# A change to a kernel

A Trainium2 kernel in raw Bass. Each change is traced through the code before it is run; then its result is given, and at the end why.

## The inputs

From the reference program:

~~~python
D_MODEL = 2048
BATCH = 1
SEQ = 256
DEPTH = 1
ALPHA = (2.0 * DEPTH) ** 0.25
BETA = (8.0 * DEPTH) ** -0.25
LN_EPS = 1e-5
RMS_EPS = 1e-5
SSD_D_INNER = 2 * D_MODEL
SSD_HEAD_DIM = 64
SSD_N_HEADS = SSD_D_INNER // SSD_HEAD_DIM
SSD_N_GROUPS = 8
SSD_HEADS_PER_GROUP = SSD_N_HEADS // SSD_N_GROUPS
SSD_D_STATE = 128
SSD_CONV_W = 4
SSD_CONV_DIM = SSD_D_INNER + 2 * SSD_N_GROUPS * SSD_D_STATE
SSD_CHUNK = 128
GLA_N_HEADS = 4
GLA_D_KEY = D_MODEL // 2
GLA_D_VALUE = D_MODEL
GLA_HEAD_K = GLA_D_KEY // GLA_N_HEADS
GLA_HEAD_V = GLA_D_VALUE // GLA_N_HEADS
GLA_GATE_RANK = 16
GLA_GATE_NORMALIZER = 16.0
GLA_CHUNK = 64
D_FF = 4 * D_MODEL
IN_SPLIT_SIZES = (SSD_D_INNER, SSD_CONV_DIM, SSD_N_HEADS, GLA_D_KEY, GLA_D_KEY, GLA_D_VALUE, GLA_D_VALUE, GLA_GATE_RANK, D_MODEL, D_MODEL)
D_IN_PROJ = SSD_D_INNER + SSD_CONV_DIM + SSD_N_HEADS + 2 * GLA_D_KEY + 2 * GLA_D_VALUE + GLA_GATE_RANK + 2 * D_MODEL
_first_inputs = first_inputs
DEPTH_2 = 2
GRID_W = 64
def setup_inputs(seed=0):
    out = dict(first_inputs(seed))
    for name, value in second_inputs(seed + 1).items():
        if name != "x":
            out[name + "_2"] = value
    return out
def setup_inputs(seed=0):
    import zlib
    import numpy as np
    out = dict(_drawn_inputs(seed))
    spreads = {}
    factors = {'norm_pre_2': 4.485,
     'norm_post_2': 6.879,
     'a_q_norm_2': 8.0,
     'a_k_norm_2': 8.0,
     'b_q_norm_2': 8.0,
     'b_kv_norm_2': 8.0,
     'c_rpb_2': 8.0}
    for name, (base, spread) in spreads.items():
        noise = np.random.default_rng([zlib.crc32(name.encode()), seed]).standard_normal(out[name].shape)
        drawn = base * np.exp(spread * noise) if base else spread * noise
        out[name] = __import__('jax').numpy.asarray(drawn.astype(out[name].dtype))
    for name, factor in factors.items():
        out[name] = (out[name] * factor).astype(out[name].dtype)
    return out
~~~

## The kernel

This version passes the check below. Parts that the changes do not touch are left out, as marked.

~~~python
from contextlib import ExitStack
import numpy as np
import concourse.bass as bass
import concourse.mybir as mybir
F32 = mybir.dt.float32
F32R = mybir.dt.float32r
ALU = mybir.AluOpType
ACT = mybir.ActivationFunctionType
AX = mybir.AxisListType.X
P = 128
S = 256
NT = S // P
# ... lines 13 to 20 left out
DRAIN, STORE = 3, 5
LEAD = 6
SSD_FIRST, SSD_PACE = 54, 26
GLA_PACE = 26
LOWER_FIRST = 8
SSD_IN = 2 * D
SSD_G, SSD_HG, SSD_P, SSD_N = 8, 8, 64, 128
SSD_H = SSD_G * SSD_HG
# ... lines 29 to 34 left out
GLA_H, GLA_K, GLA_V, GLA_C, GLA_R = 4, 256, 512, 64, 16
# ... lines 36 to 40 left out
COL_DT = COL_XBC + SSD_IN + 2 * SSD_G * SSD_N
COL_Q = COL_DT + SSD_H
COL_K = COL_Q + GLA_H * GLA_K
COL_V = COL_K + GLA_H * GLA_K
# ... lines 45 to 74 left out
CH = SSD_HG * SSD_P
HB = SSD_HG // 2
DEC_PARTS = tuple((t, hb) for t in range(NT) for hb in range(2))
SSD_UPPER = 4
# ... lines 79 to 87 left out
SSD_STEP = {"load": 0, "u": 3, "taps": (4, 6, 10, 12), "second": 2, "fourth": 9, "dec": 6, "cb": 8, "z": 12, "x": 14, "y": 18, "off": 21, "out": 25}
# ... lines 89 to 91 left out
GLA_STEP = {"gk": 0, "qk": 3, "cs": 8, "att": 13, "o": 17, "out": 20}
# ... lines 93 to 109 left out
    def __init__(self, nc, ctx, name, values, engines="pe act dve"):
# ... lines 111 to 113 left out
class Block:
    def __init__(self, number, first, weight, x0, kts, n, kind, info, every):
        self.number, self.first, self.weight, self.x0, self.kts, self.n = number, first, weight, x0, kts, n
        self.kind, self.info, self.every = kind, info, every
# ... lines 118 to 120 left out
        self.last = first + self.pieces - 1
        self.order, self.tiles = list(range(self.pieces)), None
        self.before, self.ends, self.flush = [], False, False
# ... lines 124 to 128 left out
    def drain_at(self):
        return min(DRAIN, self.pieces - 1)
# ... lines 131 to 133 left out
def in_turn(blocks):
# ... lines 135 to 138 left out
    last = None
    for b in blocks:
        for q in range(b.pieces):
            name = b.halved.get(q)
            if group and name != last:
                close()
            last = name
# ... lines 146 to 178 left out
def turned_store(dma, to, tile, signal):
    for b in range(S // SQUARE):
        t, part = b * SQUARE // P, slice(b * SQUARE % P, b * SQUARE % P + SQUARE)
        dma(to[:, :, b, :].rearrange("m p f -> p m f"),
            tile[part, t, :].rearrange("p (m f) -> p m f", f=SQUARE)).then_inc(*signal())
# ... lines 184 to 195 left out
def schedule(i):
    blocks, sides = [], []
    def block(weight, x0, kts, n, kind, *info, every=2):
        first = blocks[-1].last + 1 if blocks else 0
        blocks.append(Block(len(blocks), first, weight, x0, kts, n, kind, info, every))
        return blocks[-1]
    def beside(b, name, *info, at=None):
        sides.append((b.first + (b.every - 1 if at is None else at), name, info))
    def edge_of(n, last):
        left = HALVED
        for b in reversed(last):
# ... lines 207 to 211 left out
        sides.append((b.last if b is last[-1] else last[-1].last, "edge", (n,)))
        if n < 3:
            last[-1].turns[last[-1].pieces - 1, 1] = (n, 0)
# ... lines 215 to 217 left out
        for m, at in enumerate(((0, 0), (2, 0), (3, 0), (1, 1), (3, 1), (5, 0), (4, 1))):
            b.turns[at] = (n, m + 1)
    w_in = i["w_in"][0]
    def into(col, every=1):
        return block(weight_at(w_in, col, BLK), 0, KT, BLK, "dram", "proj", col, every=every)
    w_dt, w_gk = weight_at(w_in, COL_DT, SSD_H), weight_at(w_in, COL_GK, GLA_R)
    into(COL_BC).before = [("start",)]
    block(lambda q: w_dt(q) + w_gk(q), 0, KT, SSD_H + GLA_R, "shared_in")
    beside(into(COL_BC + BLK), "shared", at=0)
    for j in range(2, 2 * SSD_G * SSD_N // BLK):
        into(COL_BC + j * BLK)
    for g in range(SSD_G):
# ... lines 230 to 236 left out
    for g in range(SSD_G):
        sides.append((SSD_FIRST + g * SSD_PACE, "ssd", (g,)))
    at = SSD_FIRST + SSD_G * SSD_PACE
    sides.append((at, "gla_begin", ()))
    for h in range(GLA_H):
        sides.append((at + 6 + h * GLA_PACE, "gla", (h,)))
    beside(blocks[-1], "lower", at=0)
# ... lines 244 to 248 left out
    beside(b, "heads_o", at=0)
# ... lines 250 to 275 left out
    for l in range(LAYERS):
        w_in2 = i["w_in_2"][l]
        def into2(col):
            return block(weight_at(w_in2, col, BLK), 0, KT, BLK, "dram", "proj2", col, l, every=1)
# ... lines 280 to 284 left out
        def up_q(col, n):
            block(weight_at(i["b_w_uq_2"][l], col, n), KT + 8, B_QL // P, n, "dram", "latent", col, l, every=1)
        def up_kv(col):
            block(weight_at(i["b_w_ukv_2"][l], col, BLK), KT + 12, B_KVL // P, BLK, "dram", "latent",
# ... lines 289 to 300 left out
        sides.append((begin + 2 * KT // QK + DRAIN, "latents", (l,)))
# ... lines 302 to 314 left out
        edge_of(2 + l, blocks[-2:])
    blocks[-1].ends = True
    sides.sort(key=lambda one: one[0])
    return blocks, sides
def emit(nc, ctx, values, i, out):
    tallies = []
    def tally(name, step=1):
        tallies.append(Tally(nc, ctx, name, values, step))
        return tallies[-1]
    def stage(name, engines="pe act dve"):
# ... lines 325 to 331 left out
    def scratch(name, shape):
        return nc.dram_tensor(name, shape, F32, kind="Internal").ap()
# ... lines 334 to 339 left out
    arena = sb("arena", [P, 14080])
# ... lines 341 to 344 left out
        def __init__(self, at=0):
# ... lines 346 to 356 left out
    before_proj = scratch("proj", [CONV_W - 1 + S, N_IN])
    dram = {
        "proj": before_proj[CONV_W - 1:, :],
# ... lines 360 to 363 left out
    proj, proj2 = rows(dram["proj"]), rows(dram["proj2"])
    gated = rows(scratch("gated", [S, D]))
    heads_y = turned_scratch("heads_y", SSD_G - SSD_UPPER)
    heads_o = turned_scratch("heads_o", GLA_H)
    hidden_by_feature = [turned_scratch(f"hidden{f}", NB - 1) for f in range(FF // D)]
    by_feature = {("proj", COL_BC + j * BLK): None for j in range(2 * SSD_G * SSD_N // BLK)}
    by_feature.update({("proj", COL_Q + j * BLK): None for j in range(2 * GLA_H * GLA_K // BLK)})
    by_feature.update({("proj2", col): None for col in (C2_Q, C2_K)})
    by_feature = {at: turned_scratch(f"{at[0]}_{at[1]}", 1)[0] for at in by_feature}
    skew = scratch("skew", [C_H * DR, GRID, P])
    decays = scratch("decays", [NT * SSD_H, P])
    blocks, sides = schedule(i)
    places = [(b, q) for b in blocks for q in range(b.pieces)]
    landed = [tally(f"raw{n}_landed", 16) for n in range(RAW_RING)]
    split_hi = tally("split_hi")
    split_lo = tally("split_lo")
    summed = tally("summed")
    drain_act = tally("drain_act")
    drain_dve = tally("drain_dve")
    stored = [tally(f"stored{n}", 16) for n in range(2)]
    branch_out = [tally(f"branch{n}_out", 16) for n in range(2)]
    load = [tally(f"load{n}", 16) for n in range(4)]
    half_in = [tally(f"half{n}_in", 16) for n in range(2)]
    gate_in = tally("gate_in", 16)
    hidden_out = [tally(f"hidden{n}_out", 16) for n in range(2)]
    hidden_in = [tally(f"hidden{n}_in", 16) for n in range(2)]
    total_in = tally("total_in", 16)
    columns_in = tally("columns_in", 16)
    bias_in = tally("bias_in", 16)
    post_in = [tally(f"post{j}_in", 16) for j in range(NB)]
    xr_in = [tally(f"xr{j}_in", 16) for j in range(NB)]
    ident_in = tally("ident_in", 16)
    first_in = [tally(f"first{p}_in", 16) for p in range(FINE)]
    second_in = [tally(f"second{p}_in", 16) for p in range(FINE)]
    zeros_out = tally("zeros_out", 16)
    taps_in = [tally(f"taps{n}_in", 16) for n in range(TAP_RING)]
# ... lines 400 to 405 stand in the diff
    shared = stage("shared", "pe act dve pool")
    ssd = stage("ssd")
    turned = stage("turned")
    gla = stage("gla")
    merge = stage("merge")
    total_up = stage("total", "act dve")
    edge = stage("edge")
    tail = tally("tail")
    hidden = stage("hidden", "pe act dve")
    unit = stage("unit")
    post = stage("post", "act dve")
    def both_landed(b):
        return [sent_off(c) for n in range(2) for c in [last_store(b, n)] if c is not None]
    def sent_off(c):
        return (branch_out if c.kind == "ssd_branch" else stored)[c.half][c.number]
    def last_store(b, half):
        done = [c for c in blocks[:b.number + 1] if c.half == half and c.kind in ("dram", "shared_in", "ssd_branch")]
        return done[-1] if done else None
    def store_before(b):
        return last_store(blocks[b.number - 1], b.half) if b.number else None
    def drained_by(b):
        if b.kind == "shared_in":
            return drain_act[b.number]
        return drain_dve[b.number] if b.own is None else edge.dve["sum", b.own, b.info[1], NT - 1]
    start_of = {}
    for b in blocks:
        start_of.setdefault((b.kind, *b.info), b)
    room = Room()
    xin = room(KT, S)
    room = Room()
# ... lines 436 to 450 left out
    xt = room(NT, CH)
# ... lines 452 to 463 left out
    gkw = room(GLA_H, GLA_K)
    g_q, g_k, g_v, g_g = room(GLA_K // P, S), room(GLA_K // P, S), room(NT, GLA_V), room(NT, GLA_V)
    gk = room(NT, GLA_K)
    dk, last = room(2, 2 * NT), room(2, 2 * NT)
# ... lines 468 to 475 left out
    g_o = room(NT, GLA_V)
# ... lines 477 to 540 left out
    def tensor():
# ... lines 542 to 566 left out
        def ssd_shared():
            yield 5
            pe.wait_ge(*ident_in[()])
            pe.wait_ge(*drain_act[start_of["shared_in",].number])
# ... lines 571 to 588 left out
        def ssd_group(g):
            yield SSD_STEP["cb"]
# ... lines 591 to 599 left out
            yield SSD_STEP["y"]
# ... lines 601 to 612 left out
            if g < SSD_UPPER:
                yield SSD_STEP["out"]
                pe.wait_ge(*ssd.dve["out", g])
                for t in range(NT):
                    turn(5 + t, xt[:, t, :]).then_inc(*ssd.pe("out", g, t))
        def gla_head(h):
            yield GLA_STEP["gk"]
            if h == 0:
                pe.wait_ge(*load[2]["low"])
                pe.wait_ge(*ssd.dve["out", SSD_G - 1])
# ... lines 623 to 629 left out
            yield GLA_STEP["cs"]
# ... lines 631 to 636 left out
            yield GLA_STEP["att"]
# ... lines 638 to 653 left out
            yield GLA_STEP["o"]
# ... lines 655 to 685 left out
        def attend(key, at, q_of, k_of, value, probs, pt, gate, rotated=None):
# ... lines 687 to 758 left out
        stages = {"start": at_start, "shared": ssd_shared, "ssd": ssd_group, "lower": nothing,
                  "gla_begin": nothing, "gla": gla_head, "heads_o": nothing, "sum_begins": nothing, "norm_weights": nothing,
                  "edge": nothing, "skew": nothing, "latents": latents, "grouped": grouped,
                  "latent_unit": latent_unit, "neighbour": neighbour, "post_begins": nothing, "hidden": nothing}
        def result(b):
            if b.kind == "gla_branch":
# ... lines 765 to 770 left out
            if b.kind == "hidden" and b.info[1] == NB - 1:
# ... lines 772 to 776 left out
        def factor_ready(b, q, ts):
# ... lines 778 to 783 left out
            if b.kind == "sum" and b.info[1] == 0 and q % 2 == 0:
# ... lines 785 to 793 left out
            if b.kind == "ssd_branch" and b.info[0] == 0:
# ... lines 795 to 799 left out
            if b.kind == "gla_branch" and b.info[0] == 0 and q % 2 == 0:
                pe.wait_ge(*merge.dve["o_lo", 2 * k + 1])
            if b.kind == "dram" and b.info[0] == "latent" and b.info[1] in (0, 2 * BLK) and q == 0:
                pe.wait_ge(*unit.dve["latent_lo", b.info[2], 1 if b.info[1] else 0, 1])
        def stream():
            beside = Beside(stages, sides)
            for b, q, ts in in_turn(blocks):
# ... lines 807 to 811 left out
                if q == 0 and ts[0] == 0:
# ... lines 813 to 815 left out
                    if b.number >= 2:
                        pe.wait_ge(*drained_by(blocks[b.number - 2]))
                if b.kind == "shared_in":
# ... lines 819 to 841 left out
                if b.number and q == b.drain_at and not (blocks[b.number - 1].flush or blocks[b.number - 1].own is not None):
                    result(blocks[b.number - 1])
# ... lines 844 to 850 left out
    def scalar():
        act = nc.scalar
        A = act.activation
        def convert(p):
            b, q = places[p]
# ... lines 856 to 890 left out
        def ssd_shared():
# ... lines 892 to 910 left out
            act.dma_start(decays, flat(t_b)).then_inc(*side_out("decays"))
        def ssd_group(g):
            if g == 0:
                all_stored(start_of["dram", "proj", COL_XBC])
                act.wait_ge(*side_out["decays"])
            else:
                all_stored(start_of["dram", "proj", COL_XBC + g * BLK])
                act.wait_ge(*ssd.pe["off", g - 1])
                act.wait_ge(*ssd.dve["squares", g - 1, 0])
            for c in range(CONV_T):
                block, at = divmod((c * SSD_G + g) * P, BLK)
                act.dma_start(uin[:, c:c + 1, :], turned_rows(by_feature["proj", COL_BC + block * BLK])[
# ... lines 923 to 934 left out
            yield SSD_STEP["second"]
            taps(1)
            yield SSD_STEP["u"]
# ... lines 938 to 945 left out
            yield SSD_STEP["dec"]
            act.wait_ge(*load[2]["ssd", g])
            act.wait_ge(*ssd.dve["gt", g])
            for t in range(NT):
                yield SSD_STEP["dec"] + t
# ... lines 951 to 956 left out
                    act.wait_ge(*ssd.act["lag", g, t, hb])
                    A(some, some, ACT.Exp, scale=-1.0).then_inc(*ssd.act("dec", g, t, hb))
            act.wait_ge(*ssd.dve["tap", g, 0])
            taps(2)
            yield SSD_STEP["cb"]
            act.wait_ge(*ssd.pe["cb", g])
            act.wait_ge(*ssd.dve["cbm", g])
            A(cross, bank[4][:, S:S + P], ACT.Copy).then_inc(*ssd.act("cross", g))
            yield SSD_STEP["fourth"]
            act.wait_ge(*ssd.dve["tap", g, 1])
            taps(3)
            yield SSD_STEP["z"]
            all_stored(start_of["dram", "proj", COL_Z + g * BLK])
            if g:
                act.wait_ge(*ssd.dve["out", g - 1])
            act.dma_start(z, proj[:, :, COL_Z + g * CH:COL_Z + (g + 1) * CH]).then_inc(*load[1]("ssd", g))
            act.dma_start(nw, row_of(i["ssd_norm_w"][0][g * CH:(g + 1) * CH], CH)).then_inc(*load[1]("ssd", g))
            yield SSD_STEP["x"]
            act.wait_ge(*ssd.dve["tap", g, CONV_W - 1])
            for t in range(NT):
                A(xt[:, t, :], xt[:, t, :], ACT.Silu).then_inc(*ssd.act("xt", g, t))
            yield SSD_STEP["y"]
            act.wait_ge(*load[1]["ssd", g])
            for t in range(NT):
                A(z[:, t, :], z[:, t, :], ACT.Silu).then_inc(*ssd.act("z", g, t))
            yield SSD_STEP["off"]
            root_of(ssd, (g,), flat(ysum))
            yield SSD_STEP["out"]
            if g < SSD_UPPER:
# ... lines 986 to 998 stand in the diff
            all_stored(start_of["dram", "proj", COL_GATE])
            gate_of(s_gate, s_grow, 0, 0)
            end = start_of["ssd_branch", 0].first
            for n in range(4):
                for t in range(NT):
                    yield LOWER_FIRST + 3 * n + t
                    m = 2 * n + t
                    act.wait_ge(*turned.dve["turned", m])
                    if t == 0:
                        act.wait_ge(*summed[end - KT // QK + 2 * n + 1])
                    high(7, 4 * n, t).then_inc(*turned.act("hi", m))
                if n + 2 < 4:
                    act.wait_ge(*turned.dve["turned", 2 * n + 1])
                    fetch(n + 2)
# ... lines 1013 to 1019 stand in the diff
            for to, name in ((tri64, "causal64"), (most, "most64"), (least, "least64")):
                act.dma_start(to, i[name]).then_inc(*load[2]("low"))
            act.dma_start(gkw[0:GLA_R, :, :].rearrange("p h k -> p (h k)"), i["gla_gk_w"][0]).then_inc(*load[2]("low"))
            act.dma_start(gkw[GLA_R:GLA_R + 1, :, :].rearrange("p h k -> p (h k)"), i["gla_gk_b"]).then_inc(
                *load[2]("low"))
            act.dma_start(gnw, row_of(i["gla_norm_w"][0], GLA_V)).then_inc(*load[2]("low"))
            yield
        def gla_head(h):
            if h:
                act.wait_ge(*gla.dve["out", h - 1])
                act.wait_ge(*gla.pe["o", h - 1, NT - 1])
            all_stored(start_of["dram", "proj", COL_G])
            for to, at, n in ((g_q, COL_Q, GLA_K), (g_k, COL_K, GLA_K)):
                block, c = divmod(h * n, BLK)
                act.dma_start(to, turned_rows(by_feature["proj", at + block * BLK])[:, c // P:(c + n) // P, :]).then_inc(
                    *load[3]("gla", h))
            act.dma_start(g_v, proj[:, :, COL_V + h * GLA_V:COL_V + (h + 1) * GLA_V]).then_inc(*load[0]("gla", h))
            yield GLA_STEP["gk"]
            act.wait_ge(*gla.dve["abs", h])
            A(flat(e2), flat(e2), ACT.Exp, scale=-1.0).then_inc(*gla.act("exp", h))
            act.wait_ge(*gla.dve["u", h])
            A(flat(gk), flat(e3), ACT.Ln).then_inc(*gla.act("ln", h))
            act.wait_ge(*gla.act.now)
            A(flat(e1), flat(gk), ACT.Exp, scale=-1.0).then_inc(*gla.act("inverse", h))
            yield GLA_STEP["qk"] + 1
            all_stored(start_of["dram", "proj", COL_G + h * BLK])
            act.dma_start(g_g, proj[:, :, COL_G + h * GLA_V:COL_G + (h + 1) * GLA_V]).then_inc(*load[1]("gla", h))
            yield GLA_STEP["cs"]
            act.wait_ge(*gla.dve["last", h])
            A(flat(e1), bank[4][:, :], ACT.Exp).then_inc(*gla.act("e1", h))
            A(flat(e2), bank[4][:, :], ACT.Exp, scale=-1.0).then_inc(*gla.act("e2", h))
            for c in (0, 2, 1):
                for kk in range(2):
                    at = slice(kk * S + c * GLA_C, kk * S + (c + 1) * GLA_C)
                    op = A(flat(e3)[:, at], bank[4][:, at], ACT.Exp, scale=-1.0, bias=last[:, kk, c:c + 1])
                op.then_inc(*gla.act("left", h, (0, 2, 1).index(c)))
                if c == 0:
                    A(flat(dk), flat(last), ACT.Exp).then_inc(*gla.act("dk", h))
            yield GLA_STEP["att"]
            act.wait_ge(*gla.dve["att", h])
            A(att[0:GLA_C, 0:NT, GLA_C:P], bank[4][0:GLA_C, 0:S].rearrange("p (t n) -> p t n", t=NT)[:, :, GLA_C:P],
              ACT.Copy).then_inc(*gla.act("inner", h))
            A(att[:, NT, :], bank[4][:, 2 * P:3 * P], ACT.Copy).then_inc(*gla.act("cross", h))
            yield GLA_STEP["att"] + 1
            act.wait_ge(*load[1]["gla", h])
            for t in range(NT):
                A(g_g[:, t, :], g_g[:, t, :], ACT.Silu).then_inc(*gla.act("g", h, t))
            yield GLA_STEP["o"]
            for t in range(NT):
                act.wait_ge(*gla.pe["o", h, t])
                A(flat(e2), bank[5 + t][:, :], ACT.Square, accum_out=osum[:, t, :]).then_inc(*gla.act("squares", h, t))
# ... lines 1071 to 1081 stand in the diff
                act.dma_start(o_in[:, n, :, :], turned_rows(heads_o[n])).then_inc(*load[n]("heads_o", n))
            begin = start_of["ssd_branch", NB - 1].first
            for n in range(NB):
                for t in range(NT):
                    k = 2 * n + t
                    yield 3 + 3 * n + t
                    act.wait_ge(*merge.dve["o_turned", k])
                    act.wait_ge(*summed[begin + 2 * n + 1])
                    high(4 + k % 4, 4 * n, t).then_inc(*merge.act("o_hi", k))
        def gate_of(gate, grow, j, which):
            at = COL_GATE + which * D + j * BLK
            act.dma_start(gate, proj[:, :, at:at + BLK]).then_inc(*mix_in[which](j))
            act.dma_start(grow, row_of(i["gate_bias"][0, which][j * BLK:(j + 1) * BLK], BLK)).then_inc(
                *mix_in[which](j))
        def sigmoid(gate, which, j):
            for t in range(NT):
                act.wait_ge(*merge.dve["gate", which, j, t])
                A(gate[:, t, :], gate[:, t, :], ACT.Sigmoid).then_inc(*merge.act("gate", which, j, t))
        def others(j):
            if j:
                act.wait_ge(*merge.dve["merged", j - 1, NT - 1])
            all_stored(start_of["ssd_branch", j])
            act.dma_start(other, gated[:, :, j * BLK:(j + 1) * BLK]).then_inc(*other_in(j))
            gate_of(m_gate, m_grow, j, 1)
        def sum_begins(n):
            if n == 0:
                others(0)
                yield
                act.wait_ge(*merge.dve["o_turned", 7])
                for c in range(NB):
# ... lines 1112 to 1202 left out
        def make_skew(l):
# ... lines 1204 to 1209 left out
            act.dma_start(skew, wide(la.edge[0:C_H * DR, :].unsqueeze(1), [C_H * DR, GRID, P])).then_inc(
                *side_out("skew", l))
# ... lines 1212 to 1269 left out
        def fetch_gate(key, gate, col):
            all_stored(start_of["dram", "proj2", col // BLK * BLK if col < C2_CQ else col, key[0]])
            act.dma_start(gate, proj2[:, :, col:col + UW]).then_inc(*gate_in(*key))
        def grouped(l, u):
# ... lines 1274 to 1277 left out
            else:
                act.wait_ge(*unit.pe["latent", l, 0, NT - 1])
                act.wait_ge(*unit.dve["latent_lo", l, 0, NT - 1])
                act.wait_ge(*side_out["skew", l])
            at = C2_AQ + u * UW
            all_stored(start_of["dram", "proj2", C2_AK, l])
            all_stored(start_of["dram", "proj2", at, l])
# ... lines 1285 to 1300 left out
        def latent_unit(l):
# ... lines 1302 to 1304 left out
            lat = rows(dram["latent"])
            for n in range(4):
                all_stored(start_of["dram", "latent", n * BLK, l])
# ... lines 1308 to 1318 left out
        def neighbour(l):
# ... lines 1320 to 1322 left out
            for to, at in ((nu.q, C2_Q), (nu.k, C2_K)):
                all_stored(start_of["dram", "proj2", at, l])
                act.dma_start(to, turned_rows(by_feature["proj2", at])).then_inc(*load[3]("unit", *key))
            all_stored(start_of["dram", "proj2", C2_V, l])
# ... lines 1327 to 1344 left out
        stages = {"start": at_start, "shared": ssd_shared, "ssd": ssd_group, "lower": turned_lower,
                  "gla_begin": gla_begin, "gla": gla_head, "heads_o": turn_heads_o, "sum_begins": sum_begins, "norm_weights": norm_weights,
                  "edge": edge_stage, "skew": make_skew, "latents": latents, "grouped": grouped,
                  "latent_unit": latent_unit, "neighbour": neighbour, "post_begins": post_begins, "hidden": hidden_turned}
        def scaled(b):
            if b.kind == "latent_in" or b.info[0] == "proj2":
# ... lines 1351 to 1353 left out
        def result(b):
            before = store_before(b)
            if b.kind == "shared_in":
                act.wait_ge(*summed[b.last])
# ... lines 1358 to 1360 left out
            if b.kind == "dram":
                act.wait_ge(*summed[b.last])
                if before:
                    act.wait_ge(*sent_off(before))
                    if before.kind == "shared_in":
# ... lines 1366 to 1368 left out
            if b.kind == "latent_in":
                n, l = b.info
                act.wait_ge(*summed[b.last])
# ... lines 1372 to 1375 left out
            if b.kind == "ssd_branch":
                h = b.info[0]
                sigmoid(s_gate, 0, h)
            if b.kind == "gla_branch":
# ... lines 1380 to 1388 left out
            if b.kind == "hidden" and b.info[1] == NB - 1:
# ... lines 1390 to 1401 left out
        def store(b):
            if b.kind == "ssd_branch":
# ... lines 1404 to 1409 left out
        def stream():
            beside = Beside(stages, sides)
            for b in blocks:
# ... lines 1413 to 1415 left out
                for q in range(b.pieces):
# ... lines 1417 to 1419 left out
                    if p + AHEAD < len(places):
                        convert(p + AHEAD)
                    if b.kind == "sum" and b.info[0][0] == "rest" and b.info[1] == 2 + q:
                        squares_of(blocks[b.number - 2])
                    if b.number and q == b.drain_at and not (blocks[b.number - 1].flush or blocks[b.number - 1].own is not None):
                        result(blocks[b.number - 1])
                    if b.number and q == b.store_at and not (blocks[b.number - 1].flush or blocks[b.number - 1].own is not None):
                        store(blocks[b.number - 1])
# ... lines 1428 to 1435 left out
        for t in branch_out + [side_out]:
            act.wait_ge(*t.now)
    def vector():
        dve = nc.vector
        TT, STT, TS = dve.tensor_tensor, dve.scalar_tensor_tensor, dve.tensor_scalar
        def convert(p):
            b, q = places[p]
# ... lines 1443 to 1508 left out
            dve.wait_ge(*shared.act["left"])
            TT(tab[:, DW, :], tab[:, DT, :], alog, ALU.mult).then_inc(*shared.dve("dw"))
        def ssd_group(g):
            if g == 0:
                dve.memset(ut[:, :, 0:CONV_W - 1], 0.0).then_inc(*ssd.dve("zeros"))
                dve.wait_ge(*shared.dve["dw"])
                dve.wait_ge(*shared.act["left"])
            else:
                dve.wait_ge(*ssd.pe["off", g - 1])
                dve.wait_ge(*ssd.dve.now)
                dve.wait_ge(*ssd.act["root", g - 1])
                dve.wait_ge(*ssd.act["dec", g - 1, NT - 1, 1])
            dve.tensor_copy(gt, tab[:, :, g * SSD_HG:(g + 1) * SSD_HG]).then_inc(*ssd.dve("gt", g))
            def conv(tiles):
                for c in tiles:
                    dve.wait_ge(*ssd.act["first", g, c])
                for w in range(1, CONV_W):
                    for c in tiles:
                        if w > 1:
                            dve.wait_ge(*ssd.dve["conv", g, w - 1, c])
                        STT(cv[:, c, :], ut[:, c, w:w + S], cw[:, c, w:w + 1], cv[:, c, :], ALU.mult,
                            ALU.add).then_inc(*ssd.dve("conv", g, w, c))
            def tap(w):
                slot = w % TAP_RING
                u, by = tap_u[:, slot, :, :], wide(tap_w[:, slot, :].unsqueeze(1), [P, NT, CH])
                dve.wait_ge(*taps_in[slot][g, w])
                if w:
                    TT(u, u, by, ALU.mult).then_inc(*ssd.dve("product", g, w))
                    dve.wait_ge(*ssd.dve["product", g, w])
                    dve.wait_ge(*ssd.dve["tap", g, w - 1])
# ... lines 1539 to 1545 stand in the diff
                dve.wait_ge(*ssd.dve["product", g, 0])
                TT(xt, xt, wide(tap_b.unsqueeze(1), [P, NT, CH]), ALU.add).then_inc(*ssd.dve("tap", g, 0))
            yield SSD_STEP["u"] - 1
            dve.wait_ge(*load[3]["ssd", g])
            if g == 0:
                dve.wait_ge(*ssd.dve["zeros"])
            else:
                dve.wait_ge(*ssd.pe["off", g - 1])
            for c in range(CONV_T):
                op = turn(ut[:, c, CONV_W - 1:], uin[:, c, :])
            op.then_inc(*ssd.dve("u", g))
            yield SSD_STEP["u"]
            conv(range(CONV_T))
            for w in (0, 1):
                yield SSD_STEP["taps"][w]
                tap(w)
            yield SSD_STEP["cb"]
            dve.wait_ge(*ssd.pe["cb", g])
            for t in range(NT):
                op = TT(cbm[:, t, :], bank[4][:, t * P:(t + 1) * P], tri, ALU.mult)
            op.then_inc(*ssd.dve("cbm", g))
            dve.wait_ge(*ssd.dve.now)
            for t, hb in DEC_PARTS:
                some = dec[:, t, hb * HB:(hb + 1) * HB, :]
                dve.wait_ge(*ssd.act["dec", g, t, hb])
                TT(some, some, wide(cbm[:, t, :].unsqueeze(1), [P, HB, P]), ALU.mult).then_inc(
                    *ssd.dve("dec", g, t, hb))
            for w in (2, 3):
                yield SSD_STEP["taps"][w]
                tap(w)
            yield SSD_STEP["x"]
            for t in range(NT):
                dve.wait_ge(*ssd.act["xt", g, t])
                TT(by_head(xdt[:, t, :]), by_head(xt[:, t, :]),
                   wide(gt[:, DT + t, :].unsqueeze(2), [P, SSD_HG, SSD_P]), ALU.mult)
            TT(by_head(xw), by_head(xt[:, 0, :]), wide(gt[:, DW, :].unsqueeze(2), [P, SSD_HG, SSD_P]),
               ALU.mult).then_inc(*ssd.dve("xw", g))
            def skip(t):
                yt = xt[:, t, :]
# ... lines 1585 to 1591 left out
            def gated_squares(t):
                yt = xt[:, t, :]
# ... lines 1594 to 1599 left out
            yield SSD_STEP["y"]
            skip(0)
            gated_squares(0)
            yield SSD_STEP["y"] + 1
            skip(1)
            yield SSD_STEP["off"]
# ... lines 1606 to 1608 left out
            dve.wait_ge(*ssd.dve.now)
            TT(xt[:, 1, :], xt[:, 1, :], yo, ALU.add).then_inc(*ssd.dve("both", g))
            dve.wait_ge(*ssd.dve.now)
            gated_squares(1)
            dve.wait_ge(*ssd.dve.now)
            root_of(ssd, (g,), flat(ysum), flat(ysum), CH, 1e-5)
            yield SSD_STEP["off"] + 1
            dve.wait_ge(*ssd.act["root", g])
            dve.wait_ge(*load[1]["ssd", g])
            for t in range(NT):
                op = STT(xt[:, t, :], xt[:, t, :], ysum[:, t, :], nw, ALU.mult, ALU.mult)
            op.then_inc(*ssd.dve("out", g))
            if g < SSD_UPPER:
                yield SSD_STEP["out"]
                for t in range(NT):
                    dve.wait_ge(*ssd.act["hi", g, t])
                    lower(5 + t, KT + 4 * g, t).then_inc(*ssd.dve("lo", g, t))
        def turned_lower():
            for n in range(4):
                for t in range(NT):
                    yield LOWER_FIRST + 3 * n + t - 1
                    m = 2 * n + t
                    dve.wait_ge(*half_in[n % 2][n])
                    if m:
                        dve.wait_ge(*turned.dve["lo", m - 1])
                    turn(by_tile(bank[7]), halves[n % 2][:, :, tokens(t)]).then_inc(*turned.dve("turned", m))
                    yield LOWER_FIRST + 3 * n + t
                    dve.wait_ge(*turned.act["hi", m])
                    lower(7, 4 * n, t).then_inc(*turned.dve("lo", m))
# ... lines 1638 to 1644 stand in the diff
        def gla_head(h):
            yield GLA_STEP["gk"]
            dve.wait_ge(*gla.pe["gk", h])
            if h:
                dve.wait_ge(*gla.act["squares", h - 1, NT - 1])
                dve.wait_ge(*gla.dve.now)
            else:
                dve.wait_ge(*ssd.dve["out", SSD_G - 1])
            x = bank[4][:, :]
            dve.tensor_copy(flat(e1), x).then_inc(*gla.dve("raw", h))
            dve.wait_ge(*gla.dve.now)
            STT(flat(e2), flat(e1), -1.0, flat(e1), ALU.mult, ALU.max).then_inc(*gla.dve("abs", h))
            dve.wait_ge(*gla.act["exp", h])
            TS(flat(e3), flat(e2), 1.0, None, ALU.add).then_inc(*gla.dve("u", h))
            dve.wait_ge(*gla.dve.now)
            STT(flat(e2), flat(e3), -1.0, flat(e2), ALU.add, ALU.subtract).then_inc(*gla.dve("rest", h))
            yield GLA_STEP["gk"] + 1
            dve.wait_ge(*gla.act["inverse", h])
            dve.wait_ge(*gla.dve.now)
            TT(flat(e2), flat(e2), flat(e1), ALU.mult).then_inc(*gla.dve("correction", h))
            dve.wait_ge(*gla.dve.now)
            TT(flat(gk), flat(gk), flat(e2), ALU.subtract).then_inc(*gla.dve("log", h))
            dve.wait_ge(*gla.dve.now)
            STT(flat(gk), x, 0.0, flat(gk), ALU.min, ALU.subtract).then_inc(*gla.dve("gk", h))
            yield GLA_STEP["qk"]
            dve.wait_ge(*load[3]["gla", h])
            if h:
                dve.wait_ge(*gla.pe["o", h - 1, NT - 1])
                dve.wait_ge(*gla.dve["normed", h - 1, NT - 1])
                dve.wait_ge(*gla.act["squares", h - 1, NT - 1])
            else:
                dve.wait_ge(*ssd.pe["off", SSD_G - 1])
            for to, source, name in ((bank[5], g_q, "q"), (bank[6], g_k, "k")):
                turn(to[:, :], flat(source)).then_inc(*gla.dve("turned_" + name, h))
            yield GLA_STEP["cs"]
# ... lines 1680 to 1682 left out
            dve.tensor_copy(last, ends).then_inc(*gla.dve("last", h))
            by_kk = lambda a: a.rearrange("p (k n) -> p k n", k=2)
            q, k = by_kk(bank[5][:, :]), by_kk(bank[6][:, :])
            dve.wait_ge(*gla.act["e1", h])
            STT(g_qt[:, :, 0:S], q, GLA_K ** -0.5, by_kk(flat(e1)), ALU.mult, ALU.mult).then_inc(*gla.dve("q", h))
            dve.wait_ge(*gla.act["e2", h])
            TT(g_kt, k, by_kk(flat(e2)), ALU.mult).then_inc(*gla.dve("k", h))
            yield GLA_STEP["cs"] + 1
            for n, (c, to) in enumerate(((0, g_kd[:, :, 0:GLA_C]), (2, g_kd[:, :, GLA_C:P]), (1, g_k2[:, :, GLA_C:P]))):
                dve.wait_ge(*gla.act["left", h, n])
                TT(to, k[:, :, tok_of(c)], by_kk(flat(e3))[:, :, tok_of(c)], ALU.mult).then_inc(
                    *gla.dve("kd", h, n))
            dve.wait_ge(*gla.act["dk", h])
            dve.wait_ge(*gla.dve.now)
            for kk in range(2):
                TS(g_qt[:, kk, S:S + GLA_C], g_qt[:, kk, tok_of(3)], dk[:, kk, 2:3], None, ALU.mult)
                op = TS(g_k2[:, kk, 0:GLA_C], g_kd[:, kk, 0:GLA_C], dk[:, kk, 1:2], None, ALU.mult)
            op.then_inc(*gla.dve("k2", h))
            yield GLA_STEP["att"]
            dve.wait_ge(*gla.pe["att", h])
            dve.wait_ge(*gla.dve["zeros"])
            for half in range(2):
                part = part_of(half)
                inner = att[part, 0:NT, part]
                TT(inner, bank[4][part, 0:NT * P].rearrange("p (t n) -> p t n", t=NT)[:, :, part],
                   wide(most[part, :].unsqueeze(1), [GLA_C, NT, GLA_C]), ALU.min).then_inc(*gla.dve("most", h, half))
                dve.wait_ge(*gla.dve.now)
                TT(inner, inner, wide(least[part, :].unsqueeze(1), [GLA_C, NT, GLA_C]), ALU.max).then_inc(
                    *gla.dve("att", h))
            yield GLA_STEP["o"]
            dve.wait_ge(*gla.act["squares", h, NT - 1])
            root_of(gla, (h,), flat(osum), flat(osum), GLA_V, 1e-5)
# ... lines 1715 to 1721 stand in the diff
                dve.wait_ge(*gla.act["g", h, t])
                dve.wait_ge(*gla.dve.now)
                op = TT(g_o[:, t, :], g_o[:, t, :], g_g[:, t, :], ALU.mult)
            op.then_inc(*gla.dve("out", h))
        def turn_heads_o():
            for n in range(NB):
                for t in range(NT):
                    k = 2 * n + t
                    yield 2 + 3 * n + t
                    dve.wait_ge(*load[n]["heads_o", n])
                    dve.wait_ge(*gla.dve["normed", GLA_H - 1, NT - 1])
                    if k >= 4:
                        dve.wait_ge(*merge.dve["o_lo", k - 4])
                    if k == 0:
                        dve.wait_ge(*gla.pe["o", GLA_H - 1, NT - 1])
                    turn(by_tile(bank[4 + k % 4]), o_in[:, n, :, tokens(t)]).then_inc(*merge.dve("o_turned", k))
                    yield 3 + 3 * n + t
                    dve.wait_ge(*merge.act["o_hi", k])
                    lower(4 + k % 4, 4 * n, t).then_inc(*merge.dve("o_lo", k))
        def sigmoid(gate, grow, which, j):
            dve.wait_ge(*mix_in[which][j])
            for t in range(NT):
                TT(gate[:, t, :], gate[:, t, :], grow, ALU.add).then_inc(*merge.dve("gate", which, j, t))
        def edge_stage(n):
            ends = [b for b in blocks if b.own == n]
            def taken(b, t):
                j = b.info[1]
                dve.wait_ge(*(summed[b.last] if t else tail[b.number]))
                dve.wait_ge(*drain_dve.now)
# ... lines 1751 to 2053 left out
        stages = {"start": at_start, "shared": ssd_shared, "ssd": ssd_group, "lower": turned_lower,
                  "gla_begin": gla_begin, "gla": gla_head, "heads_o": turn_heads_o, "sum_begins": nothing, "norm_weights": nothing,
                  "edge": edge_stage, "skew": make_skew, "latents": latents, "grouped": grouped,
                  "latent_unit": latent_unit, "neighbour": neighbour, "post_begins": nothing, "hidden": hidden_turned}
        def out_of_bank(b, to, sums):
            if b.kind == "latent_in" or b.info[0] == "proj2":
# ... lines 2060 to 2062 left out
        def result(b):
            before = store_before(b)
            dve.wait_ge(*summed[b.last])
            if b.kind == "shared_in":
                return
            if b.kind == "dram":
# ... lines 2069 to 2073 left out
            if b.kind == "latent_in":
# ... lines 2075 to 2080 left out
            if b.kind == "ssd_branch":
# ... lines 2082 to 2089 left out
            if b.kind == "gla_branch":
# ... lines 2091 to 2106 left out
            if b.kind == "hidden":
# ... lines 2108 to 2121 left out
            if b.kind == "sum":
# ... lines 2123 to 2145 left out
        def stream():
            beside = Beside(stages, sides)
            for b in blocks:
# ... lines 2149 to 2151 left out
                for q in range(b.pieces):
# ... lines 2153 to 2155 left out
                    if p + AHEAD < len(places):
                        convert(p + AHEAD)
                    if b.number and q == b.drain_at and not (blocks[b.number - 1].flush or blocks[b.number - 1].own is not None):
                        result(blocks[b.number - 1])
# ... lines 2160 to 2165 left out
    def gpsimd():
# ... lines 2167 to 2176 left out
        def sends(some):
            for b in some:
                pool.wait_ge(*drain_act[b.number])
                if b.kind == "shared_in":
                    pool.dma_start(dram["shared"], drained[0:b.n, b.half, 0, 0:S]).then_inc(*stored[b.half](b.number))
                    continue
                pool.wait_ge(*drain_dve[b.number])
                if b.info[:2] in by_feature:
                    turned_store(pool.dma_start, by_feature[b.info[:2]], drained[:, b.half, :, :],
                                 lambda: stored[b.half](b.number))
                    continue
                to = rows(dram[b.info[0]])[:, :, b.info[1]:b.info[1] + b.n]
                pool.dma_start(to, drained[:, b.half, :, 0:b.n]).then_inc(*stored[b.half](b.number))
        def biases(l):
            pool.wait_ge(*unit.pe["turned_out", l, "b", 0, NT - 1])
            pool.wait_ge(*unit.dve["out_lo", l, "b", 0, NT - 1])
            pool.wait_ge(*side_out["skew", l])
            pool.dma_start(nu.mask, rows(i["window"])).then_inc(*bias_in(l))
            for r in range(ROWS):
                half = slice((r % 2) * GRID, (r % 2 + 1) * GRID)
                for hh in range(C_H):
                    pool.dma_start(nu.bias[half, r // 2, hh * S:(hh + 1) * S].rearrange("p (a b) -> p a b", a=ROWS),
                                   bass.AP(skew.tensor, (hh * DR + ROWS - 1 - r) * GRID * P + GRID - 1,
                                           [[P - 1, GRID], [GRID * P, ROWS], [1, GRID]])).then_inc(*bias_in(l))
        def residual(l):
            pool.wait_ge(*unit.pe["turned_out", l, "c", 0, NT - 1])
            pool.wait_ge(*unit.dve["out_lo", l, "c", 0, NT - 1])
            pool.wait_ge(*out_done[l, NT - 1])
            first = start_of["sum", ("rest", l), 0, True].first
            for at, j, weights in RESIDUAL[l]:
                pool.wait_ge(*summed[first + at])
                cols = slice(j * BLK, (j + 1) * BLK)
                if weights:
                    pool.dma_start(post_g[:, cols], row_of(i["norm_post_2"][l][cols], BLK)).then_inc(*post_in[j](l))
# ... lines 2211 to 2217 stand in the diff
                pool.wait_ge(*drain_dve[b.number])
                turned_store(pool.dma_start, hidden_by_feature[f][j], hid[:, b.half, :, :],
                             lambda: hidden_out[j % 2](f, j))
        for l in range(LAYERS):
            sends([b for b in sent if b.info[0] in ("proj2", "latent") and b.info[-1] == l])
            biases(l)
            residual(l)
        for t in stored:
            pool.wait_ge(*t.now)
    def sync():
        sp = nc.sync
        for p, (b, q) in enumerate(places):
            slot = p % RAW_RING
            if p >= RAW_RING:
                sp.wait_ge(*split_lo[p - RAW_RING])
            if b.number == 0:
                pair = slice(q * QK, (q + 1) * QK)
                sp.dma_start(xin[:, pair, :], i["x_t"][:, pair, :]).then_inc(*load[q % 4]("x", q))
            col = 0
            for part in b.weight(b.order[q]):
                if p < FINE:
                    sp.dma_start(raw[:, p, 0, :], part[:, 0, :]).then_inc(*first_in[p]())
                    sp.dma_start(raw[:, p, 1, :], part[:, 1, :]).then_inc(*second_in[p]())
                    continue
                width = part.shape[-1]
                sp.dma_start(raw[:, slot, 0:b.per, col:col + width], part).then_inc(*landed[slot](p))
                col += width
        for m in RESULT:
            c, t = CHUNKS[m]
            cols = slice(c * BLK, (c + 1) * BLK)
# ... lines 2248 to 2276 left out
def conv_layout(w, b):
    both = np.concatenate([w[0], b], axis=0)
    x, bc = both[:, :SSD_IN], both[:, SSD_IN:]
    x = x.reshape(CONV_W + 1, SSD_G, CH).transpose(1, 0, 2)
    bc = bc.reshape(CONV_W + 1, CONV_T, SSD_G, P).transpose(2, 3, 1, 0)
    return {"taps": np.ascontiguousarray(x),
            "conv": np.ascontiguousarray(bc.reshape(SSD_G, P, CONV_T * (CONV_W + 1)))}
def feature_layout(x):
    return np.ascontiguousarray(x.T.reshape(KT, P, S).transpose(1, 0, 2))
def build(shapes, out_shape):
    def one(nc, values):
        i = {n: nc.dram_tensor(f"in_{n}", s, F32, kind="ExternalInput").ap() for n, s in shapes.items()}
        out = nc.dram_tensor("out", out_shape, F32, kind="ExternalOutput").ap()
# ... lines 2290 to 2306 left out
~~~

## The check

Each version is built for the chip and then run in the instruction-level simulator with its race detector on. The run must end, and the outputs must be finite and agree with the reference within bounds. A version can fail by a data race, a semaphore race, a deadlock, NaN or inf, wrong values, a read of memory that it has not written, or a refusal by the build. The simulator fills memory that was never written with NaN and refuses most reads of bytes that still belong to an earlier tile.

## Change 1, to the kernel above

~~~diff
--- before.py
+++ after.py
@@ -400,6 +400,7 @@
     mix_in = [tally(f"mix{n}_in", 16) for n in range(2)]
     other_in = tally("other_in", 16)
     side_out = tally("side_out", 16)
+    heads_out = tally("heads_out", 16)
     out_done = tally("out_done", 16)
     result_out = tally("result_out", 16)
     start = stage("start", "act dve")
@@ -986,13 +987,10 @@
                 for t in range(NT):
                     act.wait_ge(*ssd.pe["out", g, t])
                     high(5 + t, KT + 4 * g, t).then_inc(*ssd.act("hi", g, t))
-            else:
-                act.wait_ge(*ssd.dve["out", g])
-                turned_store(act.dma_start, heads_y[g - SSD_UPPER], xt, lambda: side_out("heads_y", g))
         def turned_lower():
             def fetch(n):
                 act.dma_start(halves[n % 2], turned_rows(heads_y[n])).then_inc(*half_in[n % 2](n))
-            act.wait_ge(*side_out["heads_y", SSD_G - 1])
+            act.wait_ge(*heads_out["heads_y", SSD_G - 1])
             act.wait_ge(*ssd.pe["off", SSD_G - 1])
             fetch(0)
             fetch(1)
@@ -1013,7 +1011,7 @@
         def gla_begin():
             act.wait_ge(*ssd.dve["out", SSD_G - 1])
             act.wait_ge(*ssd.pe["off", SSD_G - 1])
-            act.wait_ge(*side_out["heads_y", SSD_G - 1])
+            act.wait_ge(*heads_out["heads_y", SSD_G - 1])
             act.wait_ge(*turned.dve["ones"])
             act.wait_ge(*stored[1][start_of["shared_in",].number])
             act.dma_start(lowt[0:GLA_R, :], dram["shared"][SSD_H:SSD_H + GLA_R, :]).then_inc(*load[2]("low"))
@@ -1071,11 +1069,8 @@
                 act.wait_ge(*gla.act.now)
             yield GLA_STEP["o"] + 1
             root_of(gla, (h,), flat(osum))
-            yield GLA_STEP["out"]
-            act.wait_ge(*gla.dve["out", h])
-            turned_store(act.dma_start, heads_o[h], g_o, lambda: side_out("heads_o", h))
         def turn_heads_o():
-            act.wait_ge(*side_out["heads_o", GLA_H - 1])
+            act.wait_ge(*heads_out["heads_o", GLA_H - 1])
             act.wait_ge(*gla.dve["out", GLA_H - 1])
             act.wait_ge(*gla.pe["o", GLA_H - 1, NT - 1])
             for n in range(NB):
@@ -1539,7 +1534,7 @@
                     TT(xt, xt, u, ALU.add).then_inc(*ssd.dve("tap", g, w))
                     return
                 if g > SSD_UPPER:
-                    dve.wait_ge(*side_out["heads_y", g - 1])
+                    dve.wait_ge(*heads_out["heads_y", g - 1])
                 elif g:
                     dve.wait_ge(*ssd.pe["out", g - 1, NT - 1])
                 TT(xt, u, by, ALU.mult).then_inc(*ssd.dve("product", g, 0))
@@ -1638,7 +1633,7 @@
         def gla_begin():
             dve.wait_ge(*ssd.dve["out", SSD_G - 1])
             dve.wait_ge(*ssd.pe["off", SSD_G - 1])
-            dve.wait_ge(*side_out["heads_y", SSD_G - 1])
+            dve.wait_ge(*heads_out["heads_y", SSD_G - 1])
             dve.memset(lowt[0:GLA_R + 1, :], 1.0).then_inc(*turned.dve("ones"))
             dve.memset(att, 0.0).then_inc(*gla.dve("zeros"))
             yield
@@ -1715,7 +1710,7 @@
             yield GLA_STEP["o"] + 1
             dve.wait_ge(*gla.act["root", h])
             if h:
-                dve.wait_ge(*side_out["heads_o", h - 1])
+                dve.wait_ge(*heads_out["heads_o", h - 1])
             for t in range(NT):
                 STT(g_o[:, t, :], bank[5 + t][:, :], osum[:, t, :], gnw, ALU.mult, ALU.mult).then_inc(
                     *gla.dve("normed", h, t))
@@ -2211,7 +2206,22 @@
                 else:
                     pool.dma_start(xr[:, :, cols], rows(out[0])[:, :, cols]).then_inc(*xr_in[j](l))
         sent = [b for b in blocks if b.kind == "dram"]
-        sends([b for b in blocks if b.kind == "shared_in" or b.kind == "dram" and b.info[0] == "proj"])
+        of_input = [b for b in blocks if b.kind == "shared_in" or b.kind == "dram" and b.info[0] == "proj"]
+        sends_between = lambda a, z: sends([b for b in of_input if a <= b.last + 1 + DRAIN < z])
+        past = 0
+        for g in range(SSD_UPPER, SSD_G):
+            at = SSD_FIRST + g * SSD_PACE + SSD_STEP["out"]
+            sends_between(past, at)
+            past = at
+            pool.wait_ge(*ssd.dve["out", g])
+            turned_store(pool.dma_start, heads_y[g - SSD_UPPER], xt, lambda: heads_out("heads_y", g))
+        for h in range(GLA_H):
+            at = SSD_FIRST + SSD_G * SSD_PACE + 6 + h * GLA_PACE + GLA_STEP["out"]
+            sends_between(past, at)
+            past = at
+            pool.wait_ge(*gla.dve["out", h])
+            turned_store(pool.dma_start, heads_o[h], g_o, lambda: heads_out("heads_o", h))
+        sends_between(past, len(places))
         for b in blocks:
             if b.kind == "hidden" and b.info[1] < NB - 1:
                 f, j = b.info
~~~

### Trace

1. Hunks in order.
 - New tally `heads_out`, step 16: one more semaphore.
 - Act `ssd_group`: the `else` branch with its wait on `ssd.dve["out", g]` and its `turned_store` of `xt` to `heads_y` goes. `turned_lower` waits on `heads_out`.
 - Act `gla_begin`: same renaming.
 - Act `gla_head`: the last yield, wait and store of `g_o` go. `turn_heads_o` waits on `heads_out`.
 - Dve `tap`, `gla_begin` and `gla_head`: three waits renamed.
 - Pool: the single `sends` of the input blocks is cut into intervals, with four `heads_y` stores and four `heads_o` stores between them.

2. The names. `heads_out("heads_y", g)` runs for g = 4..7 and `heads_out("heads_o", h)` for h = 0..3. The waits name `heads_y` 7 (act twice, dve once), `heads_y` g-1 for g = 5..7 (4, 5, 6), `heads_o` 3, and `heads_o` h-1 (0, 1, 2). Each key has its increment. The lambdas are called inside `turned_store`, so late binding of `g` and `h` does no harm. The body of `Tally` is left out. The passing code already waits on keys whose increments another engine's function emits later, such as `stored` on act, and resolves them.

3. Legality of the new queue. Pool DMAs take SBUF `xt` and `g_o`, both `room(NT, 512)`, to DRAM scratch with no cast and no PSUM. The Trainium skill's DMA page allows a plain copy from GpSimd. `turned_store` is already called with `pool.dma_start` on `drained[:, b.half, :, :]` and on `hid`. The source split has the same form: partitions outermost, 512 columns in squares. The operand is legal.

4. Does the pool read `xt` too early or too late? It waits on `ssd.dve["out", g]`, which is attached to the last of two STT instructions into `xt`. The two run in order on the same engine, and the increment is on the second. The PSUM page says engine-attached updates fire on completion, and calls the VectorE queue strict FIFO. The next writer is dve `tap(0)` of g+1. For g+1 = 5, `g > SSD_UPPER` holds, so it waits on `heads_out["heads_y", 4]`. For g = 4 the `elif` waits on `ssd.pe["out", 3, 1]`. The later product and Silu follow that tap. `xt` is closed for 4..7 by these waits, and after 7 by dve and act in `gla_begin`.

5. `g_o`: the pool waits on `gla.dve["out", h]`. The next write is the normed STT of h+1, after `heads_out["heads_o", h]`. After h = 3, act waits on `heads_o` 3 before it loads `o_in`. The DRAM readers are `fetch` (after `heads_y` 7) and the `o_in` loads (after `heads_o` 3). Does waiting only for the last key cover the earlier stores? Heads 4..6 were each awaited by dve before the next out, and the pool issues the next store only after that out. So they have landed, and the wait chain reaches act.

6. Can different increments meet one wait? Several DMAs per head add 16 each. The store for g+1 needs `out` g+1, which follows dve's wait for all of g. Store `heads_o` 0 needs gla out 0, which follows dve `gla_begin` waiting for `heads_y` 7. So no two heads are in flight together, and each awaited total can come only from its own stores. If act reaches `turned_lower` after some `heads_o` increments, `heads_y` 7 had already finished. `side_out` keeps only decays and skew in the printed lines. Act waits for decays in group 0 before the skew store. No mixing is found.

7. Waits lost with the removed act blocks. Act for g >= 4 no longer waits for `ssd.dve["out", g]` at the group's end. In group g+1, `uin` is guarded by `ssd.pe["off", g]` and squares, and `z` and `nw` by `if g: act.wait_ge(*ssd.dve["out", g - 1])`. Silu on `xt` comes after the tap. The `taps` loader's lines are left out, but the ring slots it fills are read by taps that precede `out`, in dve work that `out` does not guard alone. Group g+1's first act wait on dve squares (g, 0) comes after all taps of g, since tap 3 precedes the `xt` Silu. After group 7, `turned_lower` and `gla_begin` get `out` 7 through the pool's wait and the store, and `gla_begin` also waits directly. In GLA, head h+1 starts with `gla.dve["out", h - 1]` in its own index, so the removed wait is repeated there. After head 3, `turn_heads_o` repeats it.

8. Deadlock: does the pool now hold back a store that `out` g needs? Take g = 4: the first side place is 54 + 104 = 158, so `at` = 183. Dve emits `out` at 158 + 22 = 180. Before waiting, the pool has sent every block with `b.last + 4 < 183`. With 8-piece blocks `drain_at` is min(3, 7) = 3, so a block is drained at place last + 4. Act's wait for z is at 158 + 12 = 170. A wait that act can pass names a block that act drained earlier in its own order, hence at place 170 or before, which lies in the interval already sent. Every other step of `out` 4 lies at 180 or before. So `out` 4 needs nothing behind the pool's wait.

9. Other direction: do the blocks sent before place 183 need something the pool does later? Their drains need the previous same-half store, earlier in the same list. Tap 0 of group 5 is at 184 + 4 = 188 and needs `heads_y` 4, whose pool predecessors were drained below 183. Middle trip g = 5: `at` = 209, interval [183, 209), `out` at 206. Last, g = 7: `at` = 261, `out` at 258; `gla_begin` is at 262 and waits for that store.

10. GLA: base 262, so head 0 starts at 268, `out` is emitted at 286 and the pool's mark is 288. Head 1's mark is 314, head 2's 340, head 3's 366, with `out` at 364. The `g_g` load waits at qk + 1, step 4, far below step 20. Head h's normed waits for `heads_o` h-1, marked 24 places before. A block drained between marks is sent after an `out` that lies earlier. No cycle.

11. Is any input block lost or doubled? Intervals are [0,183), [183,209), ... [340,366), [366, len(places)), half open and contiguous, with the list order kept. Input blocks number about 41 of 8 pieces, ending near place 330, so each is sent once and in the old order. `stored` numbering is unchanged. Later pool work (hidden, second layer) still follows.

12. End of run: `heads_out` is not drained by the pool, but act waits for `heads_o` 3, its last value, before using it. Every store is therefore done.

13. The riskiest access is the pool's read of `xt` and `g_o` with stores queued between heads. It is closed by `pool.wait_ge(*ssd.dve["out", g])` and `pool.wait_ge(*gla.dve["out", h])`, the `heads_out` waits, and the place marks. What remains is the left-out lines. The forecast is a pass.

Verdict before the run: it passes the check (chance of passing: 90 in 100).

### Result

The version passed the check.

## Why change 1 passed

A near version failed with a data race:

~~~text
RaceCondition: Single-core race (core 0)
READ(arena) without proper synchronization with prior op WRITE(arena) which is DVE instruction #729, but this READ is only synchronized with DVE instructions through #728. The current op is SDMA packets on SWDGE queue 0 (qPoolDynamic) engines 0,1,2,3,4,5,6,7,8,9,10,11,12,13,14,15 (#132 on engine 0).
Prior Instruction I-22820 : DVE TensorTensor wait:S[gla_dve]>=25 out=[dt.float32@arena_set+11520:[[14080, 128], [1, 512]]] in=[dt.float32@arena_set+11520:[[14080, 128], [1, 512]], dt.float32@arena_set+4608:[[14080, 128], [1, 512]]] op=AluOpType.mult  update:S[gla_dve]++1
[cut]
~~~

From that version to this one:

~~~diff
--- before.py
+++ after.py
@@ -1070,6 +1070,4 @@
             yield GLA_STEP["o"] + 1
             root_of(gla, (h,), flat(osum))
-            yield GLA_STEP["out"]
-            act.wait_ge(*gla.dve["out", h])
         def turn_heads_o():
             act.wait_ge(*heads_out["heads_o", GLA_H - 1])
@@ -2222,5 +2220,5 @@
             sends_between(past, at)
             past = at
-            pool.wait_ge(*gla.dve["normed", h, NT - 1])
+            pool.wait_ge(*gla.dve["out", h])
             turned_store(pool.dma_start, heads_o[h], g_o, lambda: heads_out("heads_o", h))
         sends_between(past, len(places))
~~~

The place where the near version broke is the Pool queue's read of `g_o`. It holds one head's result only after two writes per tile: `STT(g_o[:, t, :], bank[5 + t][:, :], osum[:, t, :], gnw, ...)`, counted as `normed`, and then, in place, `op = TT(g_o[:, t, :], g_o[:, t, :], g_g[:, t, :], ALU.mult)`. Only the last multiply carries an increment, `op.then_inc(*gla.dve("out", h))`. The passing version sends the store after `pool.wait_ge(*gla.dve["out", h])`, which covers both tiles.

The near version waited on `gla.dve["normed", h, NT - 1]`. That increment precedes the last multiply. The message fits: the SWDGE read of `arena` is ordered with DVE only through #728, while #729 is a TensorTensor `mult` that updates `gla_dve` and writes the place it reads. By the code #729 is the multiply of tile 1, and #728 is likely its `normed` STT. Which head it is the message does not name.

The deciding rule, from the code and the message: a wait on the increment of a compute instruction covers that engine's compute writes up to that instruction and none after it. The next overwrite is held by `dve.wait_ge(*heads_out["heads_o", h - 1])`, and `xt` is held in the same way. What the near version would give on a chip is not run.

The trace in hindsight. The forecast was right. Step 5 decided it by naming the wait on `gla.dve["out", h]`, but it did not set down that `g_o` is written twice per tile and that only `out` follows the second write of tile 1; that detail is what the near run tests. Step 4 did this check for `xt`. Recounted, 158, 183, 209, 261, 262, 288 and 366 agree with the printed constants. Steps 2, 7, 8 and 11 rested on left-out lines: `Tally`, the taps loader, and the piece count 8, whose `QK` is not printed. The result settles in the simulator that the split sends make no cycle and that the names resolve.

To carry over. When a store moves to another engine's queue, check that its wait names the increment of the last in-place write to the stored buffer, not an earlier increment in the same loop.
